# A change to a kernel

A Trainium2 kernel in Tile. Each change is traced through the code before it is run; then its result is given, and at the end why.

## The inputs

From the reference program:

~~~python
D_MODEL = 1024
BATCH = 1
SEQ = 256
DEPTH = 2
DEC_BATCH = 8
DEC_SEQ = 4
PAST_LEN = 2048
PAGE_SIZE = 128
N_MIXERS = 2
N_GDN_LAYERS = (DEPTH + 1) // 2
N_SSM_LAYERS = DEPTH // 2
CONV_WIDTH = 4
EPS = 1e-6
GDN_QK_HEADS = 8
GDN_V_HEADS = 16
GDN_HEAD_DIM = 128
GDN_QK_DIM = GDN_QK_HEADS * GDN_HEAD_DIM
GDN_V_DIM = GDN_V_HEADS * GDN_HEAD_DIM
GDN_CONV_DIM = 2 * GDN_QK_DIM + GDN_V_DIM
GDN_PROJ = GDN_CONV_DIM + GDN_V_DIM + 2 * GDN_V_HEADS
GDN_CHUNK = 64
SSM_D_INNER = 2 * D_MODEL
SSM_HEAD_DIM = 64
SSM_HEADS = SSM_D_INNER // SSM_HEAD_DIM
SSM_GROUPS = 4
SSM_STATE = 128
SSM_CONV_DIM = SSM_D_INNER + 2 * SSM_GROUPS * SSM_STATE
SSM_PROJ = SSM_D_INNER + SSM_CONV_DIM + SSM_HEADS
SSM_CHUNK = 64
FFN_HIDDEN = ((-(-8 * D_MODEL // 3) + 255) // 256) * 256
kernel_name = "hybrid_gdn_ssd_adaln_decode_step"
~~~

The reference program's inputs, by name, type and shape:

~~~text
x_prompt: float32 [1, 256, 1024]
x_sample: float32 [8, 4, 1024]
c_prompt: float32 [1, 1024]
c_sample: float32 [8, 1024]
state_gdn: float32 [1, 8, 16, 128, 128]
state_gdn_conv: float32 [1, 8, 3, 4096]
state_ssm: float32 [1, 8, 32, 64, 128]
state_ssm_conv: float32 [1, 8, 3, 3072]
w_mod: float32 [2, 1024, 6144]
b_mod: float32 [2, 6144]
norm_mix: float32 [2, 1024]
norm_ffn: float32 [2, 1024]
norm_final: float32 [1024]
gdn_w_in: float32 [1, 1024, 6176]
gdn_conv_w: float32 [1, 4, 4096]
gdn_a_log: float32 [1, 16]
gdn_dt_bias: float32 [1, 16]
gdn_norm: float32 [1, 128]
gdn_w_out: float32 [1, 2048, 1024]
ssm_w_in: float32 [1, 1024, 5152]
ssm_conv_w: float32 [1, 4, 3072]
ssm_conv_b: float32 [1, 3072]
ssm_a_log: float32 [1, 32]
ssm_dt_bias: float32 [1, 32]
ssm_d: float32 [1, 32]
ssm_norm: float32 [1, 2048]
ssm_w_out: float32 [1, 2048, 1024]
ffn_w_gate_up: float32 [2, 1024, 5632]
ffn_w_down: float32 [2, 2816, 1024]
~~~

## The kernel

This version passes the check below. Parts that the changes do not touch are left out, as marked.

~~~python
from contextlib import ExitStack, contextmanager
import concourse.bass as bass
import concourse.tile as tile
from concourse import mybir
from concourse._compat import with_exitstack
F32 = mybir.dt.float32
F32R = mybir.dt.float32r
I32 = mybir.dt.int32
AF = mybir.ActivationFunctionType
ALU = mybir.AluOpType
ADD, SUB, MUL, MIN, MAX = ALU.add, ALU.subtract, ALU.mult, ALU.min, ALU.max
P = 128
NP_ = 256
NS = 32
NT = NP_ + NS
NB = 8
DM = 1024
KD = DM // P
# ... lines 19 to 22 left out
def tile_hybrid_step(ctx: ExitStack, tc: tile.TileContext, I, O):
    nc = tc.nc
    V, S, G, T, SY = nc.vector, nc.scalar, nc.gpsimd, nc.tensor, nc.sync
    const = ctx.enter_context(tc.tile_pool(name="const", bufs=1))
    wp = ctx.enter_context(tc.tile_pool(name="wp", bufs=1))
    psd = ctx.enter_context(tc.tile_pool(name="psd", bufs=3, space=bass.MemoryType.PSUM))
    psm = ctx.enter_context(tc.tile_pool(name="psm", bufs=2, space=bass.MemoryType.PSUM))
    half = []
    pss = ctx.enter_context(tc.tile_pool(name="pss", bufs=1, space=bass.MemoryType.PSUM))
    dram = ctx.enter_context(tc.tile_pool(name="dram", bufs=1, space=bass.MemoryType.DRAM))
    def pm(shape, name, tag="f"):
        if tag == "m" and half:
            if len(half) == 1:
                half.append(psm.tile([P, 512], F32, tag="m", name=name))
                t = half[1][:, 0:256]
            else:
                t = half.pop()[:, 256:512]
        else:
            t = psm.tile([P, 512], F32, tag=tag, name=name)
        n = 1
        for s in shape[1:]:
            n *= s
        v = t[:shape[0], :n]
        if len(shape) == 3:
            v = v.rearrange("p (a b) -> p a b", a=shape[1])
        elif len(shape) == 4:
            v = v.rearrange("p (a b c) -> p a b c", a=shape[1], b=shape[2])
        return v
    def mm(out, lhsT, rhs, start=True, stop=True):
        return T.matmul(out, lhsT=lhsT, rhs=rhs, start=start, stop=stop)
    def burst(calls):
        first = calls[0]()
        with tc.issue_after(first.ins), tc.high_priority(offset=4000):
# ... lines 56 to 59 left out
    def tt(out, a, b, op):
        V.tensor_tensor(out=out, in0=a, in1=b, op=op)
    def ts(out, a, s1, s2, o0, o1=ALU.bypass):
        V.tensor_scalar(out=out, in0=a, scalar1=s1, scalar2=s2, op0=o0, op1=o1)
    def act(out, a, f, bias=0.0, scale=1.0, accum=None):
        if accum is None:
            return S.activation(out=out, in_=a, func=f, bias=bias, scale=scale)
        else:
            return S.activation(out=out, in_=a, func=f, bias=bias, scale=scale, accum_out=accum)
    def cp(out, a):
        S.activation(out=out, in_=a, func=AF.Copy)
    ident = const.tile([P, P], F32, name="ident")
    ones = const.tile([P, P], F32, name="ones")
# ... lines 73 to 78 left out
    def sel(ap, pattern, base, cm, op=ALU.is_ge, fill=0.0):
        G.affine_select(out=ap, in_=ap, pattern=pattern, compare_op=op, fill=fill, base=base,
# ... lines 81 to 83 left out
    csT = const.tile([P, KD, 32], F32, name="csT")
    G.memset(csT, 0.0)
    G.memset(ones, 1.0)
# ... lines 87 to 105 left out
    x = const.tile([P, KD, NT], F32, name="x")
    hh = const.tile([P, KD, NT], F32R, name="hh")
    hl = const.tile([P, KD, NT], F32R, name="hl")
    vT = [const.tile([P, P], F32, name=f"vT{i}") for i in range(4)]
    bmodT = vT[0][:, 0:96].rearrange("p (l s k) -> p l s k", l=2, s=6)
    nmix = lambda l: vT[0][:, 96 + 8 * l:104 + 8 * l]
    nffn = lambda l: vT[0][:, 112 + 8 * l:120 + 8 * l]
    nfin = vT[2][:, 120:128]
    cwg = vT[1].rearrange("p (w r) -> p w r", w=4)
    cws = vT[2][:, 0:120].rearrange("p (w r) -> p w r", w=5)
    nwssm = vT[3][:, 0:16]
    nwg = vT[3][:, 16:17]
    def raw_tile(name):
# ... lines 119 to 129 stand in the diff
                burst([lambda q=q, k=k, r=r_: mm(pmod[32 * q:32 * q + 32, :], csT[:, k, :], r[:, 256 * q:256 * q + 256],
# ... lines 131 to 137 stand in the diff
        pt = pm([P, 2, P], "pt")
        for h in range(2):
            T.transpose(pt[:, h, :], mt[:, h * P:(h + 1) * P], ident)
        tt(m.rearrange("p (q h) r -> p h q r", h=2),
           pt.rearrange("p h (q r) -> p h q r", q=4)[:, :, :, 0:9],
           bmodT[:, l, s, :].rearrange("p (q h) -> p h q", h=2).unsqueeze(3).to_broadcast([P, 2, 4, 9]), ADD)
        if s in (1, 4):
            nw = nmix(l) if s == 1 else nffn(l)
            stt(m, m, 1.0, nw.unsqueeze(2).to_broadcast([P, KD, 9]), ADD, MUL)
        yield
    mod = {(l, s): const.tile([P, KD, 9], F32, name=f"modT{l}{s}") for l in range(2) for s in range(6)}
    todo = []
    def queue_mods(l, ss_):
        for s in ss_:
            todo.append(mod_steps(l, s, mod[l, s]))
    done = [0]
    def fill(n=1):
        while n > 0 and todo:
            try:
                next(todo[0])
                n -= 1
                done[0] += 1
            except StopIteration:
                todo.pop(0)
    def ensure(rounds):
        fill(8 * rounds - done[0])
    neaS = const.tile([P, 32], F32, name="neaS")
    lnw = const.tile([P, 1], F32, name="lnw")
    class Norm:
        def add(self, k):
            if k == 0:
                self.acc = wp.tile([P, NT], F32, tag="acc", name="acc", bufs=1)
                act(self.acc, x[:, k, :], AF.Square)
                return
            sq = sqt("sq")
            act(sq, x[:, k, :], AF.Square)
            if k < KD - 1:
                tt(self.acc, self.acc, sq, ADD)
# ... lines 176 to 178 left out
            self.ss = pm([P, NT], "ss", "f" if half else "m")
            mm(self.ss, ones, self.acc, stop=False)
            self.mm = mm(self.ss, ones, sq, start=False)
        def rstd(self):
            r = wp.tile([P, NT], F32, tag="rs", name="rs", bufs=1)
# ... lines 184 to 186 left out
        def apply(self, A, B, u=None, W=None, c0=0, at=()):
            r = None if u is not None else self.rstd()
            t = sqt("hs")[:, 0:256].rearrange("p (k t) -> p k t", k=KD)
            t4 = t.rearrange("p k (b t) -> p k b t", t=4)
            xs = (x if u is None else u)[:, :, NP_:NT].rearrange("p k (b t) -> p k b t", t=4)
            bc = lambda a: a[:, :, 1:9].unsqueeze(3).to_broadcast([P, KD, NB, 4])
            tt(t4, xs, bc(A), MUL)
            if u is None:
                tt(t, t, r[:, NP_:NT].unsqueeze(1).to_broadcast([P, KD, NS]), MUL)
            tt(t4, t4, bc(B), ADD)
            cp(hh[:, :, NP_:NT], t)
            tt(hl[:, :, NP_:NT], t, hh[:, :, NP_:NT].bitcast(F32), SUB)
            for k in range(KD):
                for i, a_ in enumerate(at):
                    if a_ == k:
                        load_early(W, c0, 4 * i, 4)
                if u is None:
                    v = sqt("hu")[:, 0:NP_]
                    stt(v, x[:, k, 0:NP_], A[:, k, 0:1], r[:, 0:NP_], MUL, MUL)
                    h = act(hh[:, k, 0:NP_], v, AF.Identity, bias=B[:, k, 0:1])
                    last = stt(hl[:, k, 0:NP_], v, B[:, k, 0:1], hh[:, k, 0:NP_].bitcast(F32), ADD, SUB)
                else:
                    v = u[:, k, 0:NP_]
                    ts(v, v, A[:, k, 0:1], B[:, k, 0:1], MUL, ADD)
                    cp(hh[:, k, 0:NP_], v)
                    tt(hl[:, k, 0:NP_], v, hh[:, k, 0:NP_].bitcast(F32), SUB)
            if u is None:
                self.after = [h, last]
        @contextmanager
        def behind(self):
            with tc.issue_after(self.after[0].ins), tc.issue_after(self.after[1].ins), \
                    tc.issue_after(self.mm.ins):
                yield
    def residual(k, ps, gt):
        stt(x[:, k, 0:NP_], ps[:, 0:NP_], gt[:, k, 0:1], x[:, k, 0:NP_], MUL, ADD)
        u = wp.tile([P, NS], F32, tag="ru", name="ru", bufs=2)
        tt(u.rearrange("p (b t) -> p b t", t=4), ps[:, NP_:NT].rearrange("p (b t) -> p b t", t=4),
           gt[:, k, 1:9].unsqueeze(2).to_broadcast([P, NB, 4]), MUL)
        tt(x[:, k, NP_:NT], x[:, k, NP_:NT], u, ADD)
    def chunk_load(W, c0, k0, nk, off=100):
        r = raw_tile("rw")
        n = nk * 256
        SY.dma_start(r[:, :n].rearrange("p (k c) -> p k c", c=256),
                     W[k0 * P:(k0 + nk) * P, c0:c0 + 256].rearrange("(k p) c -> p k c", p=P))
        wh = wp.tile([P, 1024], F32R, tag="wh", name="wh", bufs=4)
        wl = wp.tile([P, 1024], F32R, tag="wl", name="wl", bufs=2)
        with tc.high_priority(offset=off):
            cp(wh[:, :n], r[:, :n])
            tt(wl[:, :n], r[:, :n], wh[:, :n].bitcast(F32), SUB)
        return wh, wl
    early = {}
    def load_early(W, c0, k0, nk):
        early[c0, k0] = chunk_load(W, c0, k0, nk, 0)
    def dense_chunk(ps, W, c0, k0, nk, kr, xh, xl):
        wh, wl = early.pop((c0, k0), None) or chunk_load(W, c0, k0, nk)
        for m in range(2):
            for k in range(nk):
                o = k * 256 + m * P
                kk = k0 + k
# ... lines 246 to 249 left out
    def dense_g(ps, W, c0, nK, xh, xl):
        ps.extend(psd.tile([P, NT], F32, tag="d", name="pd") for _ in range(2))
        for k0 in range(0, nK, 4):
            yield from dense_chunk(ps, W, c0, k0, min(4, nK - k0), (0, nK), xh, xl)
# ... lines 254 to 274 left out
    def mix(a, na, b, nb):
        j = 0
        for i in range(na):
            next(a, None)
            yield
            while (j + 1) * na <= (i + 1) * nb:
                next(b, None)
                j += 1
                yield
        yield from a
        yield from b
    def take(g, n):
        for _ in range(n):
            next(g, None)
            yield
    def mods(n):
        for _ in range(n):
            fill(1)
# ... lines 293 to 296 left out
    def plan(text, kinds):
        gens, n = [], 0
        for w in text.split():
            make, steps = kinds[w[0]]
            gens.append(make(int(w[1:])))
            n += steps or int(w[1:])
        return chain_gens(*gens), n
    def load32(W, c0):
        r = raw_tile("rw32")
        rv = r[:, :KD * 32].rearrange("p (k c) -> p k c", c=32)
        SY.dma_start(rv, W[:, c0:c0 + 32].rearrange("(k p) c -> p k c", p=P))
        wh = wp.tile([P, 1024], F32R, tag="wh", name="wh32", bufs=4)
        wl = wp.tile([P, 1024], F32R, tag="wl", name="wl32", bufs=2)
        G.memset(wh.bitcast(F32), 0.0)
        G.memset(wl.bitcast(F32), 0.0)
        whv = wh.rearrange("p (k c) -> p k c", c=P)
        wlv = wl.rearrange("p (k c) -> p k c", c=P)
        cp(whv[:, :, 0:32], rv)
        tt(wlv[:, :, 0:32], rv, whv[:, :, 0:32].bitcast(F32), SUB)
        return whv, wlv
    def dense32(W, c0, xh, xl):
        ps = psd.tile([P, NT], F32, tag="d", name="pd")
        whv, wlv = early.pop((c0, 32), None) or load32(W, c0)
        for k in range(KD):
            mm(ps, whv[:, k, :], xh[:, k, :], start=(k == 0), stop=False)
            mm(ps, wlv[:, k, :], xh[:, k, :], start=False, stop=False)
            mm(ps, whv[:, k, :], xl[:, k, :], start=False, stop=(k == KD - 1))
# ... lines 324 to 329 left out
    def newton_rsqrt(sp, out, a, n, nm):
        y = sp.tile([P, n], F32, tag=nm + "y", name="ny")
        u = sp.tile([P, n], F32, tag=nm + "u", name="nu")
        ts(y.bitcast(I32), a.bitcast(I32), -0.5, 1597463007.0, MUL, ADD)
# ... lines 334 to 394 left out
            o = sp.tile([P, 4, 32], F32, tag="cvo", name="cvo", bufs=2)
# ... lines 396 to 440 left out
    bteA = const.tile([P, 4], F32, name="bteA")
    elS = const.tile([P, 4, 4, NB], F32, name="elS")
    kqs = const.tile([P, 2, 2, 4, NS], F32, name="kqs")
    epA = const.tile([P, 2, 2, P], F32, name="epA")
# ... lines 445 to 463 left out
    def gdn(gt1, nrm):
        W = I["gdn_w_in"][0]
        gst = ExitStack()
        half.append(0)
        gp = gst.enter_context(tc.tile_pool(name="gp", bufs=1))
        sp = gst.enter_context(tc.tile_pool(name="gsp", bufs=2))
# ... lines 470 to 580 left out
        def z_pair(j):
            r, q = j // 4, j % 4
            ps = []
            yield from dense_g(ps, W, 4096 + j * 256, KD, hh, hl)
            zs = sp.tile([P, 2, 256], F32, tag="zs", name="zs", bufs=4)
            for e in range(2):
                gate(ps[e], zs[:, e, :], zsm[:, r, e, q, :])
            zss[j] = zs
            yield
# ... lines 590 to 603 left out
        def v_pair(j):
# ... lines 605 to 608 left out
            for e in range(2):
                vf.append(sp.tile([P, 256], F32, tag="kf", name="vf"))
# ... lines 611 to 638 left out
        with tc.tile_pool(name="gp1", bufs=1) as p1:
# ... lines 640 to 655 left out
            def k_pair(p_):
# ... lines 657 to 659 left out
                for m in range(2):
                    j = 2 * p_ + m
                    kf.append(sp.tile([P, 256], F32, tag="kf", name="kf"))
# ... lines 663 to 752 left out
        def pre(j):
# ... lines 754 to 760 left out
            for c in range(2):
                for e in range(2):
                    ts(PP[:, c, e, :], PP[:, c, e, :], nb[:, c, 2 * j + e:2 * j + e + 1], 0.0, ADD, MIN)
            act(PP, PP, AF.Exp)
            pres[j] = (PP, U, Kd)
            for c in range(2):
# ... lines 767 to 772 left out
                gx = lambda x: GM[:, x:x + 1, :].to_broadcast([P, 2, P])
# ... lines 774 to 788 left out
                for o in (32, 64, 96):
# ... lines 790 to 793 left out
                    tt(U[:, c, :, o:], yd[:, c, :, o:], p[:, :, o:], SUB)
                    v = U[:, c]
                yield
        def scan(j):
            vt, zs = vts.pop(j), zss.pop(j)
            PP, U, Kd = pres.pop(j)
# ... lines 800 to 803 left out
            for c in range(2):
# ... lines 805 to 835 left out
                for e in range(2):
                    act(junk, o[:, c, e, :], AF.Square, accum=oss[:, c, e:e + 1])
# ... lines 838 to 840 left out
            rsel = lambda a: a[:, j:16:8].unsqueeze(2).to_broadcast([P, 2, 2])
            tt(oss, oss, rsel(rq2), MUL)
            f4 = lambda a: a.rearrange("p a b -> p (a b)")
            ts(f4(oss), f4(oss), 1.0 / P, EPS, MUL, ADD)
            newton_rsqrt(p2, f4(rr), f4(oss), 4, "n4")
            tt(rr, rr, rsel(rq), MUL)
            for c in range(2):
                for e in range(2):
                    ts(o[:, c, e, :], o[:, c, e, :], rr[:, c, e:e + 1], None, MUL)
# ... lines 850 to 861 left out
            tt(ol[:, :, 0:NP_], zs, oh[:, :, 0:NP_].bitcast(F32), SUB)
            ogt[j] = (oh, ol)
            yield
        def sample(r):
# ... lines 866 to 872 left out
            gx = lambda x: GM[:, x:x + 1, :].to_broadcast([P, 2, P])
# ... lines 874 to 903 left out
            tt(epA[:, r], t2, p, SUB)
            po = apply_n([cb[:, e, :] for e in range(2)], epA[:, r])
# ... lines 906 to 908 left out
            for e in range(2):
                act(junk, qo[:, e, :], AF.Square, accum=oss[:, e:e + 1])
            ts(oss, oss, rq2[:, 16 + r:17 + r], 1.0 / P, MUL, MUL)
            ts(oss, oss, EPS, None, ADD)
            rr = p2.tile([P, 2], F32, tag="srr", name="srr")
            newton_rsqrt(p2, rr, oss, 2, "n2")
            ts(rr, rr, rq[:, 16 + r:17 + r], None, MUL)
            pO = pm([P, 2, P], "spO")
            for e in range(2):
                ts(qo[:, e, :], qo[:, e, :], rr[:, e:e + 1], None, MUL)
# ... lines 919 to 923 left out
        def sample_out(r, qs):
            for q in qs:
                oh, ol = ogt[4 * r + q]
                og = zsm[:, r, :, q, :]
                cp(oh[:, :, NP_:NT], og)
                tt(ol[:, :, NP_:NT], og, oh[:, :, NP_:NT].bitcast(F32), SUB)
# ... lines 930 to 937 left out
        proj = out_proj(I["gdn_w_out"][0], ((0, 8), (8, 16)), 16, OV(0), OV(1), gt1, nrm)
        run = lambda g: [None for _ in g]
        run(pre(0))
        fk = dict(v=(v_pair, 7), z=(z_pair, 5), m=(mods, 0), s=(sample, 9), p=(lambda n: take(proj, n), 0),
                  o=(lambda n: sample_out(n // 100, range(n // 10 % 10, n % 10)), 1))
        for j, (line, more) in enumerate((
                ("v2 m4 v3", 3),
                ("v4 m1 m3 z4", 6),
                ("m4 s0 v5", -2),
                ("m2 z5 v6", -1),
                ("v7 z6 m1 o004", 1),
                ("z7 p4 m1 s1", 0),
                ("m4 p5", 3),
                ("p1 o102 m3 p6 m1 o123", -1))):
            fl, n = plan(line, fk)
            weave((scan(j), 14), (pre(j + 1) if j < 7 else None, 13), (fl, n + more))
        cv.flush()
        run(sample_out(1, range(3, 4)))
        ensure(3)
# ... lines 957 to 962 stand in the diff
        ah = fp.tile([P, KF, NT], F32R, name="ah")
        al = fp.tile([P, KF, NT], F32R, name="al")
        W, WD = I["ffn_w_gate_up"][l], I["ffn_w_down"][l]
        def main():
            for p_ in range(KF // 2):
                pg, pu, gs = [], [], []
                yield from dense_g(pg, W, p_ * 256, KD, hh, hl)
                for m in range(2):
                    t = fp.tile([P, NT], F32, tag="gs", name="gs", bufs=4)
                    act(t, pg[m], AF.Silu)
                    gs.append(t)
                yield from dense_g(pu, W, FFN + p_ * 256, KD, hh, hl)
                for m in range(2):
                    k = 2 * p_ + m
                    t = gs[m]
                    tt(t, t, pu[m], MUL)
                    cp(ah[:, k, :], t)
                    tt(al[:, k, :], t, ah[:, k, :].bitcast(F32), SUB)
            yield from out_proj(WD, ((0, KF),), KF, ah, al, gt2, nrm)
        work = late(fst)
        with prev.behind():
            next(work)
# ... lines 985 to 990 stand in the diff
    def pattern(lp, src, outs, coefs, n, nm, vw=None):
        t = late_tile(lp, nm)
        h_ = t[:, 0:n]
        cp(h_, src)
        vw = vw or (lambda a: a)
        for i, (o, (c_, m_)) in enumerate(zip(outs, coefs)):
# ... lines 997 to 1009 stand in the diff
                          kqs[:, r, 0].rearrange("p q (b t) -> p (q b) t", t=4).unsqueeze(2).to_broadcast([P, 32, 4, 4]))
        KB = [lp.tile([P, 8 * P], F32R, name=f"KB{v}") for v in range(2)]
        for h2 in range(2):
            pk = pm([P, 4, P], "lk")
            for i in range(4):
# ... lines 1015 to 1029 stand in the diff
        rows = lambda b: slice(32 * (b // 2), 32 * (b // 2) + 32)
        fillz = lambda b: G.tensor_copy(KZ[b % 3][rows(b)], KB[b % 2][rows(b)])
        fillz(0)
        fillz(1)
        yield
        for b in range(NB):
            if b > 0 and b + 1 < NB:
                if b >= 2:
                    G.memset(KZ[(b + 1) % 3][rows(b - 2)].bitcast(F32), 0.0)
                fillz(b + 1)
            for r in range(2):
                s0 = late_tile(lp, "s0u").bitcast(F32)
                s0v = s0.rearrange("p (h v) -> p h v", h=8)
                SY.dma_start(s0v, I["state_gdn"][0, b, 8 * r:8 * r + 8].rearrange("h k v -> k h v"))
                for q2 in range(2):
                    pu = pm([P, 4, P], "lu")
                    for i in range(2):
                        q = 2 * q2 + i
                        mm(pu[:, 2 * i:2 * i + 2, :].rearrange("p e v -> p (e v)"),
                           KZ[b % 3][:, (4 * r + q) * P:(4 * r + q + 1) * P], DB[:, r, q, :])
# ... lines 1050 to 1054 left out
    def ssm(gt1, nrm):
        W = I["ssm_w_in"][0]
        gst = ExitStack()
        gp = gst.enter_context(tc.tile_pool(name="sp0", bufs=1))
        yh = gp.tile([P, 16, NT], F32R, name="yh")
        yl = gp.tile([P, 16, NT], F32R, name="yl")
        dtb = gp.tile([P, 32], F32, name="sdtb")
        SY.dma_start(dtb, I["ssm_dt_bias"][0].partition_broadcast(P))
        Dp = gp.tile([P, 16], F32, name="Dp")
        Dr = gp.tile([P, 32], F32, name="Dr")
        SY.dma_start(Dr, I["ssm_d"][0].partition_broadcast(P))
# ... lines 1066 to 1070 left out
        zsA = kqs.rearrange("p r x q t -> p (r x) q t")
# ... lines 1072 to 1080 left out
        sp = gst.enter_context(tc.tile_pool(name="sp1", bufs=2))
# ... lines 1082 to 1084 left out
        f2 = lambda a: a.rearrange("p a b -> p (a b)")
        f3 = lambda a: a.rearrange("p a b c -> p (a b c)")
        def decays():
            pdt = dense32(W, 5120, hh, hl)
            room = [sp.tile([P, 2, 384], F32, tag="sD", name="dec", bufs=3).rearrange("p e t -> p (e t)")
                    for _ in range(2)]
# ... lines 1091 to 1093 left out
                def tile(shape, dtype=F32, tag=None, name=None):
                    i = 0 if at_[0] + shape[1] <= 768 else 1
                    o = at_[i]
                    at_[i] += shape[1]
                    return room[i][0:shape[0], o:o + shape[1]]
            dtT = Carve.tile([32, 512])
            cp(dtT[:, 0:NP_], pdt[0:32, 0:NP_])
            cp(dtT[:, 256:384].rearrange("p (q t) -> p q t", q=4),
               pdt[0:32, NP_:NT].unsqueeze(1).to_broadcast([32, 4, NS]))
            cp(dtT[:, 384:512].rearrange("p (b s t) -> p b s t", s=4, t=4),
               pdt[0:32, NP_:NT].rearrange("p (b t) -> p b t", t=4).unsqueeze(2).to_broadcast([32, NB, 4, 4]))
# ... lines 1105 to 1108 left out
            tt(dt, ptd, dtb.unsqueeze(1).to_broadcast([P, 4, 32]), ADD)
            softplus(Carve, f2(dt), 128, "ss")
            tt(la, dt, neaS.unsqueeze(1).to_broadcast([P, 4, 32]), MUL)
            for q in range(4):
                s = slice(32 * q, 32 * q + 32)
# ... lines 1114 to 1145 left out
            mm(f2(plast), lastS, f2(cum))
            tt(te, plast, cum, SUB)
            ts(c01, te[:, 0, :], -1.0, None, MUL)
# ... lines 1149 to 1153 left out
        def group_rstd(pn, n):
            u = sp.tile([P, 2], F32, tag="gru", name="gru")[:, :n]
            r = sp.tile([P, 2], F32, tag="grr", name="grr")[:, :n]
            ts(u, pn[:, 0:n], 0.25 / 512, EPS, MUL, ADD)
            newton_rsqrt(sp, r, u, n, f"gr{n}")
            d = sqt("dg")[:, 0:n * P]
            for c in range(n):
                ts(d[:, c * P:(c + 1) * P], ident, r[:, c:c + 1], None, MUL)
            mm(pn[:, 256:256 + n * P], ones, d)
            return pn[:, 256:256 + n * P]
        cv = Conv(sp, cws, I["state_ssm_conv"][0], 24, O[5][0, 0], O[9][0], True)
        def bc_pair(p_):
            ps = []
            yield from dense_g(ps, W, 4096 + p_ * 256, KD, hh, hl)
# ... lines 1168 to 1180 left out
        def x_pair(g, h2):
            if h2 == 0:
                xfs[g] = sp.tile([P, 4, NP_], F32, tag="xf", name="xf")
                xts[g] = sp.tile([P, 2, 4, P], F32, tag="xt", name="xt")
            xf, xt = xfs[g], xts[g]
            ps = []
            yield from dense_g(ps, W, 2048 + (4 * g + 2 * h2) * P, KD, hh, hl)
            for m in range(2):
                pp = 2 * h2 + m
                at = cv.block(ps[m], 4 * g + pp)
                cv.silu(at, xf[:, pp, :], xsA[:, pp, g, :])
                yield
            px = pm([P, 2, 2, P], "pxt")
            for m in range(2):
                for c in range(2):
                    T.transpose(px[:, c, m, :], xf[:, 2 * h2 + m, c * P:(c + 1) * P], ident)
            hs_ = 8 * g + 4 * h2
            for c in range(2):
                tt(xt[:, c, 2 * h2:2 * h2 + 2, :].rearrange("p k (e y) -> p (k e) y", e=2),
                   px[:, c].rearrange("p k (e y) -> p (k e) y", e=2),
                   dt[:, c, hs_:hs_ + 4].unsqueeze(2).to_broadcast([P, 4, 64]), MUL)
            yield
        def z_pair(g, h2):
            ps = []
            yield from dense_g(ps, W, (4 * g + 2 * h2) * P, KD, hh, hl)
            zf = sp.tile([P, 2, NP_], F32, tag="zf", name="zf", bufs=4)
            for m in range(2):
                gate(ps[m], zf[:, m, :], zsA[:, 2 * h2 + m, g, :])
            zfs[g, h2] = zf
            yield
        def prep(g):
            for pp in range(4):
                D = sp.tile([P, 2, 384], F32, tag="sD", name="D", bufs=3)
                h0 = 8 * g + 2 * pp
# ... lines 1215 to 1221 left out
                Ds[g, pp] = D
                yield
        def core(g, pt="m"):
            xf, xt = xfs.pop(g), xts.pop(g)
            CBm = epA.rearrange("p r e t -> p (r e) t")[:, 0:3, :]
            pcb = pm([P, 3, P], "pcb", pt)
            mm(f2(pcb[:, 0:2, :]), BC[:, g, 0:P], BC[:, 4 + g, :])
            mm(pcb[:, 2, :], BC[:, g, P:NP_], BC[:, 4 + g, P:NP_])
            yield
            tt(CBm[:, 0:3:2, :], pcb[:, 0:3:2, :], triU.unsqueeze(1).to_broadcast([P, 2, P]), MUL)
            V.tensor_copy(CBm[:, 1, :], pcb[:, 1, :])
            for pp in range(4):
                D = Ds.pop((g, pp))
                tt(D, D, f2(CBm).unsqueeze(1).to_broadcast([P, 2, 384]), MUL)
                py = pm([P, NP_], "py", pt)
                for e in range(2):
                    s = slice(64 * e, 64 * e + 64)
                    mm(py[s, :], xt[:, 0, pp, s], D[:, e, 0:256], stop=False)
                for e in range(2):
                    s = slice(64 * e, 64 * e + 64)
                    mm(py[s, P:], xt[:, 1, pp, s], D[:, e, 256:384], start=False)
                yield
                blk = 4 * g + pp
                stt(xf[:, pp, :], xf[:, pp, :], Dp[:, blk:blk + 1], py, MUL, ADD)
                tt(xf[:, pp, :], xf[:, pp, :], zfs[g, pp // 2][:, pp % 2, :], MUL)
                if pp == 0:
                    sq = sp.tile([P, NP_], F32, tag="sqa", name="sqa", bufs=1)
                    act(sq, xf[:, pp, :], AF.Square)
                else:
                    s1 = sqt("ssq")[:, 0:NP_]
                    act(s1, xf[:, pp, :], AF.Square)
                    tt(sq, sq, s1, ADD)
                yield
            pn = pm([P, 512], "spn", pt)
            for c in range(2):
                mm(pn[:, c:c + 1], sq[:, c * P:(c + 1) * P], ones[:, 0:1])
            xv = xt.rearrange("p c k (e y) -> p c (k e) y", e=2)
            for c in range(2):
                tt(xv[:, c], xv[:, c], te[:, c, 8 * g:8 * g + 8].unsqueeze(2).to_broadcast([P, 8, 64]), MUL)
            r = group_rstd(pn, 2)
            pst = pm([P, 4, P], "pst", pt)
            for pp in range(4):
                for c in range(2):
                    mm(pst[:, pp, :], xt[:, c, pp, :], Bt[:, c, g, :], start=(c == 0), stop=(c == 1))
# ... lines 1266 to 1269 left out
            for pp in range(4):
                blk = 4 * g + pp
                stt(xf[:, pp, :], xf[:, pp, :], nwssm[:, blk:blk + 1], r, MUL, MUL)
                cp(yh[:, blk, 0:NP_], xf[:, pp, :])
                tt(yl[:, blk, 0:NP_], xf[:, pp, :], yh[:, blk, 0:NP_].bitcast(F32), SUB)
                yield
        pyo = []
        def s0_products():
            kms = sp.tile([P, 1024], F32, tag="skms", name="skms", bufs=1)
            G.memset(kms, 0.0)
            masked_blocks(kms, BCs[:, 1])
            pyo.append(pss.tile([P, 512], F32, tag="s", name="pyo"))
            for b in range(NB):
                hs = []
                for h2 in range(2):
                    h0 = raw_tile("h0")
                    SY.dma_start(h0.rearrange("p (k n) -> p k n", k=8),
                                 I["state_ssm"][0, b, 16 * h2:16 * h2 + 16].rearrange("(k e) p n -> (e p) k n", e=2))
                    for gi in range(2):
                        s = slice(512 * gi, 512 * gi + 512)
# ... lines 1290 to 1293 left out
                        cp(h0[:, s], f2(pt))
                        hs.append(h0[:, s])
# ... lines 1296 to 1299 left out
        kg = lambda a: a.rearrange("p (g k) -> p k g", k=4).unsqueeze(3).to_broadcast([P, 4, 4, NS])
        scb_ = []
        def sample_decays():
            cbs = sp.tile([P, 1024], F32, tag="skms", name="scbs", bufs=1).rearrange("p (i t) -> p i t", i=8)
            scb_.append(cbs)
            SY.dma_start(cbs, cumsd[:].partition_broadcast(P))
            yield
            for i in range(8):
                ts(cbs[:, i, :], cbs[:, i, :], cumA[:, i:i + 1], 0.0, SUB, MIN)
            act(cbs, cbs, AF.Exp)
            yield
        def sample():
            cbs = scb_[0]
            pcb = pm([P, P], "apcb")
            mm(pcb, f2(BCs[:, 0]), f2(BCs[:, 1]))
# ... lines 1315 to 1319 left out
            for pp in range(4):
                T.transpose(pxa[:, pp, :], f2(xsA[:, pp]), ident)
            xtA = sp.tile([P, 512], F32, tag="hT", name="xtA")
            cp(xtA, f2(pxa))
# ... lines 1324 to 1328 left out
            yA = sp.tile([P, 512], F32, tag="hT", name="yA")
            tt(yA.rearrange("p (h y) -> p h y", h=8), pyo[0].rearrange("p (h y) -> p h y", h=8),
               ecA.unsqueeze(2).to_broadcast([P, 8, 64]), MUL)
            tt(yA, yA, py, ADD)
            pyT = pm([P, 4, P], "pyT")
            for pp in range(4):
                T.transpose(pyT[:, pp, :], yA[:, pp * P:(pp + 1) * P], ident)
            yield
            y1 = sp.tile([P, 4, 4, NS], F32, tag="so", name="y1s", bufs=1)
# ... lines 1338 to 1373 stand in the diff
            weave((core(g - 1, tag) if g else None, nc_), (main, n + more),
                  (prep(g) if g < 4 else None, np_), (side if m else None, m + smore))
        cv.flush()
# ... lines 1377 to 1382 stand in the diff
        bB = late_tile(lp, "bB")[:, 0:512].bitcast(F32).rearrange("p (j x) -> p j x", j=4)
        G.tensor_copy(bB.rearrange("p j (b s t) -> p (j b) s t", s=4, t=4),
                      BCs[:, 0].rearrange("p q (b t) -> p (q b) t", t=4).unsqueeze(2).to_broadcast([P, 32, 4, 4]))
        pk = pm([P, 4, P], "lb")
        for i in range(4):
            T.transpose(pk[:, i, :], bB[:, i, :], ident)
        BB = lp.tile([P, 4, 2, P], F32R, name="BB")
        pattern(lp, pk.rearrange("p a b -> p (a b)"), [BB[:, :, v, :] for v in range(2)],
                [(cK[:, v:v + 1], mK[:, v:v + 1]) for v in range(2)], 512, "lb",
                lambda a: a.rearrange("p (g n) -> p g n", g=4))
        XB = lp.tile([P, 4, 512], F32R, name="XB")
        for g in range(4):
            xt_ = late_tile(lp, "xB").bitcast(F32)
# ... lines 1396 to 1403 left out
            tt(xw, px, dtwB[:, 8 * g:8 * g + 8].unsqueeze(2).to_broadcast([P, 8, 64]), MUL)
            pattern(lp, xw.rearrange("p a b -> p (a b)"), [XB[:, g, :]], [(cD, pat[:, 1:2])], 512, "lx")
        yield
        for bq in range(4):
            for h2 in range(2):
                hv, Bz = [], []
                for g in (2 * h2, 2 * h2 + 1):
                    t = lp.tile([P, 2 * P], F32R, tag="Bz", name="Bz", bufs=3)
                    act(t, BB[:, g].rearrange("p v n -> p (v n)").bitcast(F32), AF.Copy, scale=mB[:, bq:bq + 1])
                    Bz.append(t)
                for v in range(2):
                    t = late_tile(lp, "h0u").bitcast(F32).rearrange("p (k n) -> p k n", k=8)
                    SY.dma_start(t, I["state_ssm"][0, 2 * bq + v, 16 * h2:16 * h2 + 16].rearrange(
                        "(k e) p n -> (e p) k n", e=2))
                    hv.append(t)
                for k2 in range(4):
                    pu = pm([P, 2, 2, P], "lsu")
                    for i in range(2):
                        k = 2 * k2 + i
                        g, pp = 2 * h2 + k // 4, k % 4
                        mm(pu[:, i].rearrange("p v n -> p (v n)"), XB[:, g, pp * P:(pp + 1) * P], Bz[k // 4])
                    for i in range(2):
                        k = 2 * k2 + i
                        g, pp = 2 * h2 + k // 4, k % 4
                        for v in range(2):
                            o = 8 * g + 2 * bq + v
                            stt(hv[v][:, k, :], hv[v][:, k, :], elP[:, pp, o:o + 1], pu[:, i, v, :], MUL, ADD)
# ... lines 1431 to 1435 left out
    nrm = Norm()
    with tc.tile_pool(name="boot", bufs=1) as bp:
        cin = bp.tile([9, DM], F32, name="cin")
        SY.dma_start(cin[0:1], I["c_prompt"])
        SY.dma_start(cin[1:9], I["c_sample"])
        act(cin, cin, AF.Silu)
        pc = pm([P, KD, 32], "pc")
        for k in range(KD):
            T.transpose(pc[:, k, 0:9], cin[:, k * P:(k + 1) * P], ident[:9, :9])
        cp(csT[:, :, 0:9], pc[:, :, 0:9])
        fill(2)
        vr = [bp.tile([P, P], F32, name=f"vr{i}") for i in range(4)]
        rw = lambda a: a.rearrange("(r c) -> r c", c=P)
        SY.dma_start(vr[0][0:96], I["b_mod"].rearrange("l (r c) -> (l r) c", c=P))
        SY.dma_start(vr[0][96:112], I["norm_mix"].rearrange("l (r c) -> (l r) c", c=P))
        SY.dma_start(vr[0][112:128], I["norm_ffn"].rearrange("l (r c) -> (l r) c", c=P))
        for i, n in enumerate((P, P, NS)):
            t = bp.tile([P, DM], F32, name=f"xt{i}")
            src = I["x_prompt"][0, i * P:(i + 1) * P, :] if i < 2 else I["x_sample"].rearrange("b t d -> (b t) d")
# ... lines 1455 to 1460 left out
            if i < 2:
                fill(2)
# ... lines 1463 to 1465 left out
        fill(4)
        for k in range(KD):
            nrm.add(k)
        r = nrm.rstd()
        xr = bp.tile([P, KD, NT], F32, name="xr")
        for k in range(KD):
            tt(xr[:, k, :], x[:, k, :], r, MUL)
        SY.dma_start(vr[1], I["gdn_conv_w"].rearrange("o w (r c) -> (o w r) c", c=P))
        SY.dma_start(vr[2][0:96], I["ssm_conv_w"].rearrange("o w (r c) -> (o w r) c", c=P))
        SY.dma_start(vr[2][96:120], I["ssm_conv_b"].rearrange("o (r c) -> (o r) c", c=P))
        SY.dma_start(vr[2][120:128], rw(I["norm_final"]))
        SY.dma_start(vr[3][0:16], I["ssm_norm"].rearrange("o (r c) -> (o r) c", c=P))
        SY.dma_start(vr[3][16:17], I["gdn_norm"])
# ... lines 1479 to 1482 left out
        for t in (vT[1], vT[2][:, 0:120], vT[3][:, 0:17]):
            ts(t, t, 0.5, None, MUL)
        ensure(2)
        early[6144, 32] = load32(I["gdn_w_in"][0], 6144)
        nrm.apply(mod[0, 1], mod[0, 0], xr, I["gdn_w_in"][0], 1024, ())
    gt1, sh2, sc2, gt2 = [mod[0, s] for s in (2, 3, 4, 5)]
    nrm = Norm()
    gdn(gt1, nrm)
    half.clear()
    nrm.apply(sc2, sh2, None, I["ffn_w_gate_up"][0], 0, (0,))
    c2 = ctx.enter_context(tc.tile_pool(name="const2", bufs=1))
# ... lines 1494 to 1497 left out
    pat = c2.tile([P, 3], F32, name="pat")
    cK = c2.tile([P, 2], F32, name="cK")
    mK = c2.tile([P, 2], F32, name="mK")
    cD = c2.tile([P, 1], F32, name="cD")
    with tc.tile_pool(name="boot2", bufs=1) as bp:
# ... lines 1503 to 1509 left out
        V.tensor_copy(pat, pp_[:, :, 0])
        mD = pat[:, 1:2]
        ts(cD, mD, -2.0, 1.0, MUL, ADD)
        pv2 = bp.tile([P, 2], F32, name="pv2")
        ts(pv2[:, 0:1], pat[:, 2:3], -1.0, 1.0, MUL, ADD)
        V.tensor_copy(pv2[:, 1:2], pat[:, 2:3])
        cl = bp.tile([P, 1], F32, name="cl")
        ts(cl, pat[:, 0:1], -2.0, 1.0, MUL, ADD)
        ts(cK, pv2, cl, None, MUL)
        ts(mK, pv2, pat[:, 0:1], None, MUL)
    xsA = c2.tile([P, 4, 4, NS], F32, name="xsA")
    dtwB = c2.tile([P, 32], F32, name="dtwB")
    elP = c2.tile([P, 4, 32], F32, name="elP")
    BCs = c2.tile([P, 2, 4, NS], F32, name="BCs")
    mods1 = [mod[1, s] for s in range(6)]
# ... lines 1525 to 1536 stand in the diff
            self.w = fin.tile([P, DM], F32, name="nfb")
            SY.dma_start(self.w, I["norm_final"].partition_broadcast(P))
            self.y = [fin.tile([P, DM], F32, name=f"y{i}") for i in range(3)]
            self.ss = fin.tile([P, 3, 6], F32, name="fss")
            G.memset(self.ss, 1.0)
            G.memset(self.ss[:, :, 5], EPS)
        def add(self, k):
            if k % 2 == 0 and k < 6:
                return
            k0, c = (k - 1, k // 2) if k < 6 else (k, k - 3)
            w = (k + 1 - k0) * P
            for i, n in enumerate((P, P, NS)):
                p_ = pm([P, 256], "fa", "m" if i == 2 else "f")
                for m in range(k + 1 - k0):
                    T.transpose(p_[:n, m * P:(m + 1) * P], x[:, k0 + m, i * P:i * P + n], ident)
                act(sqt("fjunk")[:n, 0:w], p_[:n, 0:w], AF.Square, scale=DM ** -0.5, accum=self.ss[:n, i, c:c + 1])
                tt(self.y[i][:n, k0 * P:k0 * P + w], p_[:n, 0:w], self.w[:n, k0 * P:k0 * P + w], MUL)
        def finish(self):
# ... lines 1555 to 1557 left out
            newton_rsqrt(fin, r, a, 3, "nf")
            for i, n in enumerate((P, P, NS)):
                dst = O[0][0, i * P:(i + 1) * P, :] if i < 2 else O[1].rearrange("b t d -> (b t) d")
                for h, s in enumerate((slice(0, 512), slice(512, DM)) if i < 2 else (slice(0, DM),)):
                    y = self.y[i][:n, s]
                    if h == 1:
                        act(y, y, AF.Copy, scale=r[:n, i:i + 1])
                    else:
                        ts(y, y, r[:n, i:i + 1], None, MUL)
# ... lines 1567 to 1573 stand in the diff
        'gdn_norm', 'gdn_w_out', 'ssm_w_in', 'ssm_conv_w', 'ssm_conv_b', 'ssm_a_log', 'ssm_dt_bias', 'ssm_d',
        'ssm_norm', 'ssm_w_out', 'ffn_w_gate_up', 'ffn_w_down']
_OUTS = [(1, 256, 1024), (8, 4, 1024), (1, 1, 16, 128, 128), (1, 1, 3, 4096), (1, 1, 32, 64, 128), (1, 1, 3, 3072),
         (1, 8, 16, 128, 128), (1, 8, 3, 4096), (1, 8, 32, 64, 128), (1, 8, 3, 3072)]
def kernel(**inputs):
    import numpy as _np
    import concourse.bacc as _bacc
    import concourse.tile as _tile
    from concourse import mybir as _mybir
    from concourse.bass_utils import run_bass_kernel_spmd as _run
    nc = _bacc.Bacc("TRN2", target_bir_lowering=False, num_devices=1)
    arrays, I, O = {}, {}, []
    for name in _INS:
        a = _np.ascontiguousarray(inputs[name])
        arrays[f"in_{name}_dram"] = a
        I[name] = nc.dram_tensor(f"in_{name}_dram", a.shape, _mybir.dt.from_np(a.dtype), kind="ExternalInput").ap()
    for i, shape in enumerate(_OUTS):
        O.append(nc.dram_tensor(f"out_{i}_dram", shape, _mybir.dt.float32, kind="ExternalOutput").ap())
    with _tile.TileContext(nc) as tc:
        tile_hybrid_step(tc, I, O)
    r = _run(nc, [arrays], core_ids=[0])
    return tuple(r.results[0][f"out_{i}_dram"] for i in range(len(_OUTS)))
~~~

## The check

Each version is built for the chip and then run in the instruction-level simulator with its race detector on. The run must end, and the outputs must be finite and agree with the reference within bounds. A version can fail by a data race, a semaphore race, a deadlock, NaN or inf, wrong values, a read of memory that it has not written, or a refusal by the build. The simulator fills memory that was never written with NaN and refuses most reads of bytes that still belong to an earlier tile. Tile gives a tile its slot at its first write; tiles of one tag take their slots in the order in which the code first writes them, while other ready work may be reordered; a deadlock over slots is found when the kernel is built.

## Change 1, to the kernel above

~~~diff
--- before.py
+++ after.py
@@ -119,11 +119,12 @@
         return wp.tile([P, 1024], F32, tag="raw", name=name, bufs=6)
     def sqt(name):
         return wp.tile([P, NT], F32, tag="sq", name=name, bufs=3)
+    spare = []
     def mod_steps(l, s, m):
         pmod = pss.tile([P, 256], F32, tag="s", name=f"mod{l}{s}")
         rs_ = []
         for k in range(KD):
-            r = raw_tile(f"wm{l}{s}{k}")
+            r = spare.pop(0)() if spare else raw_tile(f"wm{l}{s}{k}")
             SY.dma_start(r, I["w_mod"][l, k * P:(k + 1) * P, s * DM:(s + 1) * DM])
             rs_.append(r)
             if k % 2:
@@ -131,7 +132,7 @@
                                                  start=(k == 1), stop=(k == KD - 2))
                        for k, r_ in ((k, rs_[1]), (k - 1, rs_[0])) for q in range(4)])
                 rs_.clear()
-            if k < KD - 1:
+            if k:
                 yield
         mt = sqt("mt")[:, 0:256]
         cp(mt, pmod)
@@ -957,6 +958,11 @@
         run(proj)
         ensure(6)
         gst.close()
+    def hold(nrm, tiles):
+        spare.extend(tiles)
+        fill(3)
+        with tc.issue_after(nrm.mm.ins):
+            fill(4)
     def ffn(l, gt2, prev, nrm, late, n_late, n_mods):
         fst = ExitStack()
         fp = fst.enter_context(tc.tile_pool(name=f"ffn{l}", bufs=1))
@@ -985,6 +991,11 @@
         fill(n_mods[0])
         n_mods[1] = n_mods[1] if l == 0 else 96 - done[0]
         weave((main(), 136), (work, n_late), (mods(n_mods[1]), n_mods[1] + n_mods[2]) if n_mods[1] > 0 else (None, 0))
+        if l == 0:
+            ensure(8)
+            early[5120, 32] = load32(I["ssm_w_in"][0], 5120)
+            load_early(I["ssm_w_in"][0], 4096, 0, 4)
+            hold(nrm, [lambda: late_tile(lps[0], "wms").bitcast(F32)] * 4)
         fst.close()
     def late_tile(lp, name):
         return lp.tile([P, 1024], F32R, tag="st", name=name, bufs=4)
@@ -997,13 +1008,24 @@
             u = (late_tile(lp, nm + "u")[:, 0:n] if i else t[:, n:2 * n]).bitcast(F32)
             act(u, src, AF.Copy, scale=m_)
             stt(o, vw(h_.bitcast(F32)), c_, vw(u), MUL, ADD)
+    lps = []
     def late_gdn(fst):
         lp = fst.enter_context(tc.tile_pool(name="lateg", bufs=1))
+        lps.append(lp)
         selB = lp.tile([P, 4, P], F32, name="selB")
         G.memset(selB, 0.0)
         for q in range(4):
             sel(selB[:, q, :].rearrange("p (b s t) -> p b s t", s=4, t=4), [[-4, NB], [0, 4], [-1, 4]], -32 * q, 1,
                 ALU.not_equal, 1.0)
+        ddA = late_tile(lp, "ddA")[:, 0:512].bitcast(F32).rearrange("p (i x) -> p i x", i=4)
+        for i in range(4):
+            ts(ddA[:, i, :], epA[:, i // 2, i % 2, :], bteA[:, i:i + 1], None, MUL)
+        DB = lp.tile([P, 2, 4, 256], F32R, name="DB")
+        for q in range(4):
+            pd = pm([P, 512], "ld")
+            mm(pd, selB[:, q, :], ddA.rearrange("p a b -> p (a b)"))
+            pattern(lp, pd, [DB[:, :, q, :]], [(cD, pat[:, 1:2])], 512, "ld",
+                    lambda a: a.rearrange("p (r y) -> p r y", r=2))
         kB = late_tile(lp, "kB").bitcast(F32).rearrange("p (j x) -> p j x", j=8)
         for r in range(2):
             G.tensor_copy(kB[:, 4 * r:4 * r + 4, :].rearrange("p j (b s t) -> p (j b) s t", s=4, t=4),
@@ -1015,15 +1037,6 @@
                 T.transpose(pk[:, i, :], kB[:, 4 * h2 + i, :], ident)
             pattern(lp, pk.rearrange("p a b -> p (a b)"), [KB[v][:, 512 * h2:512 * h2 + 512] for v in range(2)],
                     [(cK[:, v:v + 1], mK[:, v:v + 1]) for v in range(2)], 512, "lk")
-        ddA = late_tile(lp, "ddA")[:, 0:512].bitcast(F32).rearrange("p (i x) -> p i x", i=4)
-        for i in range(4):
-            ts(ddA[:, i, :], epA[:, i // 2, i % 2, :], bteA[:, i:i + 1], None, MUL)
-        DB = lp.tile([P, 2, 4, 256], F32R, name="DB")
-        for q in range(4):
-            pd = pm([P, 512], "ld")
-            mm(pd, selB[:, q, :], ddA.rearrange("p a b -> p (a b)"))
-            pattern(lp, pd, [DB[:, :, q, :]], [(cD, pat[:, 1:2])], 512, "ld",
-                    lambda a: a.rearrange("p (r y) -> p r y", r=2))
         KZ = [lp.tile([P, 8 * P], F32R, name=f"KZ{i}") for i in range(3)]
         for t in KZ:
             G.memset(t.bitcast(F32), 0.0)
@@ -1338,36 +1351,39 @@
             tt(y1, xsA, kg(Dp), MUL)
             tt(f3(y1), f3(y1), f2(pyT), ADD)
             yield
-            tt(f3(y1), f3(y1), f3(zsA), MUL)
             sq = sp.tile([P, 4, P], F32, tag="hT", name="sqs")
-            act(f2(sq), f3(y1), AF.Square)
-            pn = pm([P, 512], "apn")
-            for pp in range(4):
-                mm(pn[:, 0:1], sq[:, pp, :], ones[:, 0:1], start=(pp == 0), stop=(pp == 3))
-            yield
-            r = group_rstd(pn, 1)
-            tt(y1, y1, kg(nwssm), MUL)
+            G.memset(sq[:, :, 96:P], 0.0)
+            yv = lambda a: a[:, :, NP_:NT].rearrange("p (g k) t -> p k g t", k=4)
             y1k = y1.rearrange("p k g t -> p k (g t)")
-            tt(y1k, y1k, r.unsqueeze(1).to_broadcast([P, 4, P]), MUL)
-            yv = lambda a: a[:, :, NP_:NT].rearrange("p (g k) t -> p k g t", k=4)
-            cp(yv(yh), y1)
-            tt(yv(yl), y1, yv(yh).bitcast(F32), SUB)
-            yield
+            for g0, g1 in ((0, 3), (3, 4)):
+                gs, cs = slice(g0, g1), slice(32 * g0, 32 * g1)
+                tt(y1[:, :, gs], y1[:, :, gs], zsA[:, :, gs], MUL)
+                act(sq[:, :, cs], y1k[:, :, cs], AF.Square)
+                pn = pm([P, 512], "apn")
+                for pp in range(4):
+                    mm(pn[:, 0:1], sq[:, pp, :], ones[:, 0:1], start=(pp == 0), stop=(pp == 3))
+                yield
+                r = group_rstd(pn, 1)
+                tt(y1[:, :, gs], y1[:, :, gs], kg(nwssm)[:, :, gs], MUL)
+                tt(y1k[:, :, cs], y1k[:, :, cs], r[:, cs].unsqueeze(1).to_broadcast([P, 4, 32 * (g1 - g0)]), MUL)
+                cp(yv(yh)[:, :, gs], y1[:, :, gs])
+                tt(yv(yl)[:, :, gs], y1[:, :, gs], yv(yh)[:, :, gs].bitcast(F32), SUB)
+                yield
         s0 = s0_products()
         seq = chain_gens
-        fill(4)
+        fill(1)
         weave((decays(), 6), (seq(*[bc_pair(p_) for p_ in range(4)]), 29), (mods(4), 18))
         smp_ = sample()
         proj = out_proj(I["ssm_w_out"][0], ((0, 12), (12, 16)), 16, yh, yl, gt1, nrm)
         kinds = dict(x=(lambda n: x_pair(n // 10, n % 10), 7), z=(lambda n: z_pair(n // 10, n % 10), 5), m=(mods, 0),
                      s=(lambda n: take(s0, n), 0), D=(lambda n: sample_decays(), 2), S=(lambda n: take(smp_, n), 0),
                      p=(lambda n: take(proj, n), 0),
-                     Z=(lambda n: mix(z_pair(n // 100, n // 10 % 10), 5, take(smp_, n % 10), n % 10), 9))
+                     Z=(lambda n: mix(z_pair(n // 100, n // 10 % 10), 5, take(smp_, n % 10), n % 10), 11))
         for g, (line, more, side, smore, nc_, np_, tag) in enumerate((
-                ("z01 z00 x00 x01", 3, "m8", 8, 0, 8, "m"),
+                ("z01 z00 x00 x01", 3, "m4", 8, 0, 8, "m"),
                 ("z11 x10 x11 z10", 5, "s28", 2, 13, 23, "f"),
                 ("x20 x21 z21 z20", 0, "s13 D2", 4, 16, 7, "m"),
-                ("x30 x31 Z304 z31 S9", 0, "", 0, 17, 9, "m"),
+                ("x30 x31 Z306 z31 S5", 0, "", 0, 17, 9, "m"),
                 ("p24", 0, "m8", 12, 15, 0, "f"))):
             main, n = plan(line, kinds)
             side, m = plan(side, kinds)
@@ -1377,6 +1393,11 @@
         for _ in proj:
             pass
         ensure(11)
+        for k0 in (0, 4):
+            load_early(I["ffn_w_gate_up"][1], 0, k0, 4)
+        flat = lambda t: t.rearrange("p a b c -> p (a b c)")
+        hold(nrm, [lambda: f2(sp.tile([P, 4, NP_], F32, tag="xf", name="wmx"))] * 2 +
+             [lambda: flat(sp.tile([P, 2, 4, P], F32, tag="xt", name="wmt"))] * 2)
         gst.close()
     def late_ssm(fst):
         lp = fst.enter_context(tc.tile_pool(name="lates", bufs=1))
@@ -1525,12 +1546,10 @@
     prev, nrm = nrm, Norm()
     ffn(0, gt2, prev, nrm, late_gdn, 36, [6, 10, 9])
     sh1, sc1, gt1, sh2, sc2, gt2 = mods1
-    ensure(8)
-    early[5120, 32] = load32(I["ssm_w_in"][0], 5120)
-    nrm.apply(sc1, sh1, None, I["ssm_w_in"][0], 4096, (0,))
+    nrm.apply(sc1, sh1)
     nrm = Norm()
     ssm(gt1, nrm)
-    nrm.apply(sc2, sh2, None, I["ffn_w_gate_up"][1], 0, (4,))
+    nrm.apply(sc2, sh2)
     fin = ctx.enter_context(tc.tile_pool(name="fin", bufs=1))
     class Final:
         def __init__(self):
@@ -1567,7 +1586,7 @@
                     SY.dma_start(dst[:, s], y)
     prev, nrm = nrm, Final()
     final[0] = nrm
-    ffn(1, gt2, prev, nrm, late_ssm, 36, [6, 0, 9])
+    ffn(1, gt2, prev, nrm, late_ssm, 36, [0, 0, 9])
     nrm.finish()
 _INS = ['x_prompt', 'x_sample', 'c_prompt', 'c_sample', 'state_gdn', 'state_gdn_conv', 'state_ssm', 'state_ssm_conv',
         'w_mod', 'b_mod', 'norm_mix', 'norm_ffn', 'norm_final', 'gdn_w_in', 'gdn_conv_w', 'gdn_a_log', 'gdn_dt_bias',
~~~

### Trace

1. The hunks, in order.
- `mod_steps` takes its first raw tiles from a list `spare` when that is non-empty. Its loop yields after k = 1..7 instead of k = 0..6.
- New `hold(nrm, tiles)`: three fill steps, then four under `issue_after(nrm.mm.ins)`.
- `ffn`, at l == 0: `ensure(8)`, `load32`, `load_early` and `hold` with four `late_tile`s (tag "st", 4 slots) come before `fst.close()`.
- `late_gdn`: appends `lp` to `lps`, and the ddA/DB block moves ahead of kB.
- `ssm` `sample`: the normalisation runs in two passes, groups 0-2 and then group 3.
- `ssm` schedule: `fill(4)` becomes `fill(1)`, "m8" becomes "m4", "Z304 … S9" becomes "Z306 … S5", and Z's weight goes from 9 to 11.
- End of `ssm`: two `load_early` calls and `hold` with two "xf" and two "xt" tiles.
- Top level: both `apply` calls lose W, and ffn(1) gets `[0, 0, 9]`.

2. Yields in `mod_steps`. Old: k = 0..6 gives 7 yields, plus the last, 8 steps. New: `if k:` yields at 1..7, 7 again, plus the last, 8 steps. Step 1 now loads k = 0 and 1 and runs the burst with `start=(k == 1)`. Step 7 runs k = 7, and step 8 does `cp(mt, pmod)`. The constant in `fill(8 * rounds - done[0])` still holds.

3. Round counts. The printed gdn lines add 4+4+4+2+1+1+4+4 = 24 to the 16 of `ensure(2)`, left-out lines may add more, and after `ensure(6)` the count is 48. ffn(0) adds 6 + 10 = 64, so `ensure(8)` leaves a generator boundary. `hold` adds 7, giving 71; `fill(1)` 72; `mods(4)` 76; "m4" 80; the later "m8" 88, which equals `ensure(11)`. The second `hold` gives 95, and ffn(1) computes `96 - done[0]` = 1. The old path also met 72, 80 and 88. The places that queue the mods are left out, but twelve rounds of eight agree with the constant 96.

4. Does `spare` feed the wrong tiles, or outlive its pool? Each `hold` starts on a boundary. Step 1 pops two lambdas (k = 0, 1), step 2 the third and step 3 the fourth. The bursts at k = 1 and k = 3 read all four, inside `fill(3)`. Tiles k = 4..7 come from `raw_tile`. So every spare tile has its DMA write and its matmul reads traced before `fst.close()` or `gst.close()`, and nothing stays in the list.

5. Shapes. `late_tile(...)` is [128, 1024] F32R bitcast to F32, the form that `s0u` also takes as a DMA target. "xf" [P, 4, 256] and "xt" [P, 2, 4, 128] both flatten to 1024 columns, matching `raw_tile`, with their own tags and sizes, so pool space does not grow. Each lambda call makes a fresh tile. The slot waits for the readers of `core(2)` and `core(3)`, all emitted earlier.

6. Slots of `pss` "s" (one). `pmod` for round 9 opens in the first `hold` and closes at `fill(1)`, before `s0_products` writes `pyo`. Round 10 opens in `mods(4)` and closes in the g = 0 side "m4" at 80; `pyo` begins with "s28" at g = 1. Its reader in `sample` is at g = 3, and round 11 is at g = 4. Round 12 stays open from the second `hold` to the single mods step of ffn(1); the printed code between has no other "s" tile. No cycle there.

7. Can `issue_after(nrm.mm.ins)` close a cycle? `self.mm` is set in `Norm.add(KD - 1)`, reached because `proj` or `main` has been drained. The edge makes later PE bursts follow it, and that matmul needs `x`, `acc` and `ones`, none from the mod in flight. Raw: one `rw32`, one `rw` and four k = 4..7 tiles make exactly six at the first `hold`; the two loads release theirs through cp and subtract, which need no held burst. At the second it is two plus four.

8. Raw pairing shifts: after steps 2, 4 and 6 one tile now stays unread, where before it was after an odd step. Through "s0" in gdn, at step 4 of a round, one of six slots is retained. Whether that sample body uses raw is left out. The printed chunk loads need a slot only until cp and tt read it, so five circulate.

9. `wl` has 2 slots. Before ssm: `load32` and the (4096, 0) chunk, the pair that the old `apply` also left. `dense32` and `bc_pair(0)` pop the keys (5120, 32) and (4096, 0). Before ffn(1): keys (0, 0) and (0, 4), two wl and two wh. `late_ssm`'s printed opening takes no "wl", and `main` pops both first. Could `z_pair(0, 0)` in ssm, also c0 = 0, take a stale (0, 0)? ffn(0) popped its own, and the new ones are stored after ssm's loop.

10. `late_gdn` order. ddA takes one "st" slot. Each `pattern` with one output takes one tile, with `u = t[:, n:2 * n]` at n = 512 filling columns 512-1023. ddA dies after four matmuls. Then kB plus two tiles is three of four. epA, bteA, cD and pat are written before ffn(0). `lps` is bound before `late_gdn` runs.

11. `sample`, values. `G.memset(sq[:, :, 96:P], 0.0)` covers what pass 1 does not write; `act` writes columns 0-95 of each k. The matmul reads all 128 columns, all written. Rows 96-127 of `pn[:, 0:1]` become 0, so u = EPS there and r is finite and unused (`r[:, 0:96]`). Pass 2 writes columns 96-127 and uses `r[:, 96:128]`. The sum over partitions and k per column is the old one, and each y1 group is scaled once.

12. Operands. `y1[:, :, gs]` is [128, 4, 3, 32] and then [128, 4, 1, 32]; zsA, kg and yv slice alike. r is the one PSUM input of its `tt`, as the Trainium skill's PSUM page demands of VectorE. The memset is GpSimd on SBUF. In each `pn`, the matmul into columns 256-383 clears the bank's has_written bits but not its data, and no accumulation onto column 0 follows.

13. Is group 3 of zsA read before it is written? `z31` fills `zsA[:, 2:4, 3]` after Z306. Two of the yields ahead of the normalisation are printed; others lie in omitted lines. The old "Z304" ran four steps before z31, and its next section read all of zsA, so a correct old kernel needs at least four yields first. Six nexts then reach at most the end of pass 1, which reads groups 0-2, written by z0x to z2x. Group 3 follows z31.

14. Does S5 finish `sample`? With K yields before the passes, K + 4 nexts are needed, and 6 + 5 = 11 are given, so K up to 7 works. Two are visible, and ten omitted lines that also hold the products would need more than five yields to break it. That is improbable but not closed by print. `p24` follows in the next plan, so yh for blocks 0-11 is in place.

15. The final gt2: one mods step inside the weave, weight 10 against 136, precedes `out_proj`. `apply` without W uses `at=()`, so `load_early` is never called with None. `self.after` is still set for `prev.behind()`.

16. Weighing. No fault was found. The riskiest new access is pass 1's early read of zsA, closed by `gs = slice(0, 3)` with six nexts before z31. The residual doubt is the hidden yield count behind S5 and the raw slot kept through "s0". The forecast is a pass.

Verdict before the run: it passes the check (chance of passing: 86 in 100).

### Result

The version passed the check. It also gave the right result on a Trainium2 chip.

## Why change 1 passed

A near version deadlocked:

~~~text
DeadlockException: Deadlock detected!
Tile scbs_10282 (needed by I-10283, InstDMACopy from kernel.py::1318) is waiting for a slot of tag 'skms' of pool 'sp1' (bufs=1); all of that tag's slots are held by skms_9213.
Tile rw_9521 (needed by I-9522, InstDMACopy from kernel.py::230) is waiting for a slot of tag 'raw' of pool 'wp' (bufs=6); all of that tag's slots are held by h0_9218, h0_9274, h0_9347, h0_9403, h0_9487, wm144_8986.
Tile pyo_9217 (needed by I-9318, InstMatmult from kernel.py::52) is waiting for a slot of tag 's' of pool 'pss' (bufs=1); all of that tag's slots are held by mod14_8883.
[cut]
~~~

From that version to this one (the hunks that bear on the fault; 2 others are left out):

~~~diff
--- before.py
+++ after.py
@@ -1381,9 +1381,9 @@
                      Z=(lambda n: mix(z_pair(n // 100, n // 10 % 10), 5, take(smp_, n % 10), n % 10), 11))
         for g, (line, more, side, smore, nc_, np_, tag) in enumerate((
-                ("z01 z00 x00 x01", 3, "m8", 8, 0, 8, "m"),
+                ("z01 z00 x00 x01", 3, "m4", 8, 0, 8, "m"),
                 ("z11 x10 x11 z10", 5, "s28", 2, 13, 23, "f"),
                 ("x20 x21 z21 z20", 0, "s13 D2", 4, 16, 7, "m"),
                 ("x30 x31 Z306 z31 S5", 0, "", 0, 17, 9, "m"),
-                ("p24", 0, "m4", 12, 15, 0, "f"))):
+                ("p24", 0, "m8", 12, 15, 0, "f"))):
             main, n = plan(line, kinds)
             side, m = plan(side, kinds)
~~~

The place most at risk was the single slot of `pss` tag "s", shared by `pmod` and `pyo`. In the passing version `hold` reaches 71, `fill(1)` 72, `mods(4)` 76 and the g = 0 side "m4" 80. Step 80 runs `cp(mt, pmod)`, so round 10 is closed before "s28" at g = 1 first writes `pyo`. Round 11 opens only at g = 4 ("m8"), after `sample` has read `pyo[0]`.

The near version had "m8" at g = 0, reaching 84. That is step 4 of round 11, with k = 4 loaded but unread until the burst at k = 5. The message shows both: `pyo_9217` waits for `mod14_8883`, and `wm144_8986` holds one raw slot beside five `h0` tiles.

Closing mod14 needs the four steps left to g = 4. Their raw tiles come behind `rw_9521`, which waits for the `h0` slots; these likely wait for products into `pyo` (the matmul lines are left out). `scbs_10282` waits behind `skms_9213` likewise.

The deciding rule, slots taken in code order at first write, is the check's, and the message names the holders. Two other hunks between the versions are not printed, so the pair of runs does not isolate this hunk; the message names the contested slot itself.

The trace in hindsight. Step 6 decided it: round 10 "closes in the g = 0 side "m4" at 80", before "s28"; its counts hold on recount, and the near message names that same slot. Step 3's 64, 71, 72, 76, 80, 88, 95 agree with the code, and step 8's one unread tile after an even step is what `wm144_8986` shows. Step 7 rested on `out_proj`, step 8 on the omitted gdn sample body, and steps 13 and 14 on the hidden yields of `sample`. The simulator pass settles for this build that slots, values and group 3 of zsA come out right; the separate chip run also gave the right result.

To carry over. When a change shifts generator steps in a plan, recount the running step number wherever another tile first takes a one-slot tag, and check that the earlier tile's last read is already emitted there, or at least does not depend on work that waits for the new tile.
